# Early u-residual subtractions moved from GPSIMD to VectorE in the routing stage, threaded through the head searches and the start of the gate work

A Trainium2 kernel in raw Bass, reviewed for correctness before it was run.

## The reference

~~~python
import jax, jax.numpy as jnp
from jax import lax
import numpy as np
D_MODEL = 1024
BATCH = 1
SEQ = 512
DEPTH = 1
DEC_BATCH = 8
DEC_SEQ = 4
PAST_LEN = 256
PAGE_SIZE = 128
HEAD_DIM = 64
N_HEADS = 12
ATTN_WIDTH = N_HEADS * HEAD_DIM
CONV_CH = D_MODEL - ATTN_WIDTH
CONV_GROUPS = CONV_CH // HEAD_DIM
CONV_WIDTH = 31
IN_COLS = 3 * ATTN_WIDTH + 2 * CONV_CH
DILATIONS = ((128, 1), (512, 4), (2048, 16))
MAX_WINDOW = 2048
BAND_BLOCK = 128
ROPE_THETA = 10000.0
ATTN_SCALE = HEAD_DIM ** -0.5
NEG_INF = -1e30
N_KEYS = 128
N_EXPERTS = N_KEYS * N_KEYS
PEER_HEADS = 8
PEER_TOPK = 16
D_QUERY = 256
HALF_Q = D_QUERY // 2
PEER_CHUNK = 256
RMS_EPS = 1e-6
LN_EPS = 1e-5
kernel_name = 'hymba_conformer_dilated_peer_step'
def rms_norm(x, g):
    xf = x.astype(jnp.float32)
    y = xf * lax.rsqrt(jnp.mean(xf * xf, axis=-1, keepdims=True) + RMS_EPS)
    return (y * g.astype(jnp.float32)).astype(x.dtype)
def rope(x, pos):
    half = HEAD_DIM // 2
    inv = jnp.power(ROPE_THETA, -jnp.arange(half, dtype=jnp.float32) * (2.0 / HEAD_DIM))
    ang = pos.astype(jnp.float32)[:, None] * inv[None, :]
    cos = jnp.cos(ang)[None, :, None, :]
    sin = jnp.sin(ang)[None, :, None, :]
    xf = x.astype(jnp.float32)
    x1, x2 = xf[..., :half], xf[..., half:]
    return jnp.concatenate([x1 * cos - x2 * sin, x2 * cos + x1 * sin], axis=-1).astype(x.dtype)
def in_projection(h, w_in):
    p = h @ w_in
    lead = p.shape[:-1]
    q = p[..., :ATTN_WIDTH].reshape(lead + (N_HEADS, HEAD_DIM))
    k = p[..., ATTN_WIDTH:2 * ATTN_WIDTH].reshape(lead + (N_HEADS, HEAD_DIM))
    v = p[..., 2 * ATTN_WIDTH:3 * ATTN_WIDTH].reshape(lead + (N_HEADS, HEAD_DIM))
    u = p[..., 3 * ATTN_WIDTH:]
    g = u[..., :CONV_CH] * jax.nn.sigmoid(u[..., CONV_CH:])
    return q, k, v, g
def banded_branch(q, k, v, dil, reach):
    b, s, h, dh = q.shape
    L = s // dil
    n = b * dil
    Q = BAND_BLOCK
    nb = -(-L // Q)
    lp = nb * Q
    def to_sub(t):
        return t.reshape(b, L, dil, h, dh).transpose(0, 2, 1, 3, 4).reshape(n, L, h, dh)
    qs = jnp.pad(to_sub(q), ((0, 0), (0, lp - L), (0, 0), (0, 0))).reshape(n, nb, Q, h, dh)
    def key_blocks(t):
        t = jnp.pad(to_sub(t), ((0, 0), (Q, lp - L), (0, 0), (0, 0))).reshape(n, nb + 1, Q, h, dh)
        return jnp.concatenate([t[:, :-1], t[:, 1:]], axis=2)
    kb = key_blocks(k)
    vb = key_blocks(v)
    qi = jnp.arange(Q)[:, None]
    ki = jnp.arange(2 * Q)[None, :]
    dist = qi + Q - ki
    blk = jnp.arange(nb)[:, None, None]
    valid = (dist >= 0) & (dist <= reach) & (blk * Q - Q + ki >= 0)
    sc = jnp.einsum('nbqhd,nbkhd->nbhqk', qs, kb, preferred_element_type=jnp.float32) * ATTN_SCALE
    sc = jnp.where(valid[None, :, None], sc, NEG_INF)
    m = sc.max(axis=-1)
    p = jnp.exp(sc - m[..., None])
    l = p.sum(axis=-1)
    o = jnp.einsum('nbhqk,nbkhd->nbqhd', p, vb.astype(jnp.float32))
    def from_sub(t):
        t = t.reshape((n, lp) + t.shape[3:])[:, :L]
        t = jnp.swapaxes(t.reshape((b, dil, L) + t.shape[2:]), 1, 2)
        return t.reshape((b, s) + t.shape[3:])
    return from_sub(o), from_sub(jnp.swapaxes(m, 2, 3)), from_sub(jnp.swapaxes(l, 2, 3))
def gathered_branch(q, k_all, v_all, offset, dil, reach):
    t = q.shape[1]
    idx = offset + jnp.arange(t)[:, None] - dil * jnp.arange(reach + 1)[None, :]
    valid = idx >= 0
    idx = jnp.maximum(idx, 0)
    kg = k_all[:, idx]
    vg = v_all[:, idx]
    sc = jnp.einsum('bthd,btrhd->bthr', q, kg, preferred_element_type=jnp.float32) * ATTN_SCALE
    sc = jnp.where(valid[None, :, None, :], sc, NEG_INF)
    m = sc.max(axis=-1)
    p = jnp.exp(sc - m[..., None])
    l = p.sum(axis=-1)
    o = jnp.einsum('bthr,btrhd->bthd', p, vg.astype(jnp.float32))
    return o, m, l
def merge_branches(parts):
    m_all = jnp.stack([pm for _, pm, _ in parts])
    l_all = jnp.stack([pl for _, _, pl in parts])
    o_all = jnp.stack([po for po, _, _ in parts])
    w = jnp.exp(m_all - m_all.max(axis=0))
    den = (w * l_all).sum(axis=0)
    out = (w[..., None] * o_all).sum(axis=0) / den[..., None]
    return out.reshape(out.shape[:2] + (ATTN_WIDTH,))
def conformer_conv(g_hist, conv_w, conv_b, ln_g, ln_b):
    y = lax.conv_general_dilated(g_hist, conv_w[:, None, :].astype(g_hist.dtype), (1,), 'VALID',
                                 dimension_numbers=('NWC', 'WIO', 'NWC'),
                                 feature_group_count=CONV_CH)
    yf = (y + conv_b).astype(jnp.float32)
    mu = jnp.mean(yf, axis=-1, keepdims=True)
    var = jnp.mean(jnp.square(yf - mu), axis=-1, keepdims=True)
    yn = (yf - mu) * lax.rsqrt(var + LN_EPS) * ln_g.astype(jnp.float32) + ln_b.astype(jnp.float32)
    return (yn * jax.nn.sigmoid(yn)).astype(g_hist.dtype)
def peer(x, w_query, keys1, keys2, exp_u, exp_v):
    T, D = x.shape
    nc = -(-T // PEER_CHUNK)
    xs = jnp.pad(x, ((0, nc * PEER_CHUNK - T), (0, 0))).reshape(nc, PEER_CHUNK, D)
    k1 = keys1.astype(jnp.float32)
    k2 = keys2.astype(jnp.float32)
    def chunk_fn(xc):
        q = (xc @ w_query).astype(jnp.float32).reshape(PEER_CHUNK, PEER_HEADS, D_QUERY)
        s1 = jnp.einsum('chk,nk->chn', q[..., :HALF_Q], k1)
        s2 = jnp.einsum('chk,nk->chn', q[..., HALF_Q:], k2)
        v1, i1 = lax.top_k(s1, PEER_TOPK)
        v2, i2 = lax.top_k(s2, PEER_TOPK)
        cand = (v1[..., :, None] + v2[..., None, :]).reshape(PEER_CHUNK, PEER_HEADS, PEER_TOPK * PEER_TOPK)
        sc, ci = lax.top_k(cand, PEER_TOPK)
        e1 = jnp.take_along_axis(i1, ci // PEER_TOPK, axis=-1)
        e2 = jnp.take_along_axis(i2, ci % PEER_TOPK, axis=-1)
        eid = e1 * N_KEYS + e2
        gate = jax.nn.softmax(sc, axis=-1)
        act = jax.nn.gelu(jnp.einsum('chkd,cd->chk', exp_u[eid], xc, preferred_element_type=jnp.float32))
        out = jnp.einsum('chk,chkd->cd', gate * act, exp_v[eid].astype(jnp.float32))
        return out.astype(xc.dtype)
    return lax.map(chunk_fn, xs).reshape(nc * PEER_CHUNK, D)[:T]
def channel_block(x, g, w_query, keys1, keys2, exp_u, exp_v):
    h = rms_norm(x, g)
    y = peer(h.reshape(-1, D_MODEL), w_query, keys1, keys2, exp_u, exp_v)
    return x + y.reshape(x.shape)
def setup_inputs(seed: int = 0) -> dict:
    key = jax.random.key(seed)
    ks = jax.random.split(key, 20)
    w_buf = min(MAX_WINDOW, PAST_LEN)
    def nrm(k, shape, s):
        return s * jax.random.normal(k, shape, jnp.float32)
    return {
        'x_prompt': nrm(ks[0], (BATCH, SEQ, D_MODEL), 1.0),
        'x_sample': nrm(ks[1], (DEC_BATCH, DEC_SEQ, D_MODEL), 1.0),
        'cache_k': nrm(ks[2], (DEPTH, DEC_BATCH, w_buf, N_HEADS, HEAD_DIM), 1.0),
        'cache_v': nrm(ks[3], (DEPTH, DEC_BATCH, w_buf, N_HEADS, HEAD_DIM), 1.0),
        'state_conv': nrm(ks[4], (DEPTH, DEC_BATCH, CONV_WIDTH - 1, CONV_CH), 0.5),
        'norm1_g': 1.0 + nrm(ks[5], (DEPTH, D_MODEL), 0.01),
        'w_in': nrm(ks[6], (DEPTH, D_MODEL, IN_COLS), D_MODEL ** -0.5),
        'conv_w': nrm(ks[7], (DEPTH, CONV_WIDTH, CONV_CH), CONV_WIDTH ** -0.5),
        'conv_b': nrm(ks[8], (DEPTH, CONV_CH), 0.01),
        'conv_ln_g': 1.0 + nrm(ks[9], (DEPTH, CONV_CH), 0.01),
        'conv_ln_b': nrm(ks[10], (DEPTH, CONV_CH), 0.01),
        'w_out': nrm(ks[11], (DEPTH, D_MODEL, D_MODEL), D_MODEL ** -0.5),
        'norm2_g': 1.0 + nrm(ks[12], (DEPTH, D_MODEL), 0.01),
        'w_query': nrm(ks[13], (DEPTH, D_MODEL, PEER_HEADS * D_QUERY), D_MODEL ** -0.5),
        'sub_keys1': nrm(ks[14], (DEPTH, N_KEYS, HALF_Q), HALF_Q ** -0.5),
        'sub_keys2': nrm(ks[15], (DEPTH, N_KEYS, HALF_Q), HALF_Q ** -0.5),
        'expert_u': nrm(ks[16], (DEPTH, N_EXPERTS, D_MODEL), D_MODEL ** -0.5),
        'expert_v': nrm(ks[17], (DEPTH, N_EXPERTS, D_MODEL), 0.5),
        'final_g': 1.0 + nrm(ks[18], (D_MODEL,), 0.01),
    }
def reference(x_prompt, x_sample, cache_k, cache_v, state_conv, norm1_g, w_in, conv_w, conv_b,
              conv_ln_g, conv_ln_b, w_out, norm2_g, w_query, sub_keys1, sub_keys2,
              expert_u, expert_v, final_g):
    bp, s = x_prompt.shape[:2]
    t = x_sample.shape[1]
    w_buf = cache_k.shape[2]
    keep = min(MAX_WINDOW, s)
    pos_p = jnp.arange(s)
    pos_s = PAST_LEN + jnp.arange(t)
    yp, ys = x_prompt, x_sample
    nkp, nvp, ncp, nks, nvs, ncs = [], [], [], [], [], []
    for l in range(DEPTH):
        q, k, v, g = in_projection(rms_norm(yp, norm1_g[l]), w_in[l])
        q = rope(q, pos_p)
        k = rope(k, pos_p)
        attn = merge_branches([banded_branch(q, k, v, dil, win // dil) for win, dil in DILATIONS])
        g_hist = jnp.concatenate([jnp.zeros((bp, CONV_WIDTH - 1, CONV_CH), g.dtype), g], axis=1)
        c = conformer_conv(g_hist, conv_w[l], conv_b[l], conv_ln_g[l], conv_ln_b[l])
        yp = yp + jnp.concatenate([attn.astype(yp.dtype), c], axis=-1) @ w_out[l]
        yp = channel_block(yp, norm2_g[l], w_query[l], sub_keys1[l], sub_keys2[l], expert_u[l], expert_v[l])
        nkp.append(k[:, s - keep:])
        nvp.append(v[:, s - keep:])
        ncp.append(g_hist[:, -(CONV_WIDTH - 1):])
        q, k, v, g = in_projection(rms_norm(ys, norm1_g[l]), w_in[l])
        q = rope(q, pos_s)
        k = rope(k, pos_s)
        k_all = jnp.concatenate([cache_k[l], k], axis=1)
        v_all = jnp.concatenate([cache_v[l], v], axis=1)
        attn = merge_branches([gathered_branch(q, k_all, v_all, w_buf, dil, win // dil)
                               for win, dil in DILATIONS])
        g_hist = jnp.concatenate([state_conv[l], g], axis=1)
        c = conformer_conv(g_hist, conv_w[l], conv_b[l], conv_ln_g[l], conv_ln_b[l])
        ys = ys + jnp.concatenate([attn.astype(ys.dtype), c], axis=-1) @ w_out[l]
        ys = channel_block(ys, norm2_g[l], w_query[l], sub_keys1[l], sub_keys2[l], expert_u[l], expert_v[l])
        nks.append(k)
        nvs.append(v)
        ncs.append(g_hist[:, -(CONV_WIDTH - 1):])
    y_prompt = rms_norm(yp, final_g)
    y_sample = rms_norm(ys, final_g)
    return (y_prompt, y_sample, jnp.stack(nkp), jnp.stack(nvp), jnp.stack(ncp),
            jnp.stack(nks), jnp.stack(nvs), jnp.stack(ncs))
_drawn_inputs = setup_inputs
def setup_inputs(seed=0):
    import zlib
    import numpy as np
    out = dict(_drawn_inputs(seed))
    spreads = {}
    factors = {'norm1_g': 3.192,
     'conv_ln_g': 71.48,
     'conv_ln_b': 69.843,
     'final_g': 190.852,
     'conv_b': 4.051,
     'norm2_g': 22.762}
    for name, (base, spread) in spreads.items():
        noise = np.random.default_rng([zlib.crc32(name.encode()), seed]).standard_normal(out[name].shape)
        drawn = base * np.exp(spread * noise) if base else spread * noise
        out[name] = __import__('jax').numpy.asarray(drawn.astype(out[name].dtype))
    for name, factor in factors.items():
        out[name] = (out[name] * factor).astype(out[name].dtype)
    return out
~~~

## The kernel before

This version passed the check below.

Parts that the change does not touch are left out, as marked.

~~~python
from contextlib import ExitStack
import numpy as np
import concourse.bass as bass
from concourse import mybir
F32 = mybir.dt.float32
F32R = mybir.dt.float32r
BF16 = mybir.dt.bfloat16
U32 = mybir.dt.uint32
ALU = mybir.AluOpType
ACT = mybir.ActivationFunctionType
AX_X = mybir.AxisListType.X
P = 128
D = 1024
KT = D // P
SEQ = 512
DEC_B, DEC_T = 8, 4
NS = DEC_B * DEC_T
T = SEQ + NS
HT = T // 2
TILES = 5
ROWS = [P] * 4 + [NS]
HD, NH = 64, 12
AW = NH * HD
PAIRS = NH // 2
CH = D - AW
TAPS = 31
PAST = 256
CB = 256
NCB = (3 * AW + 2 * CH) // CB
NSK = PAST + NS
GROUP = 4
HALF = PAIRS // 2
HALF_W = HALF * P
SU = 2 * (DEC_B // GROUP)
NEG = -1.0e30
SCALE = HD ** -0.5
RMS_EPS, LN_EPS = 1e-6, 1e-5
DILATIONS = ((128, 1), (512, 4), (2048, 16))
PH, TOPK, NK = 8, 16, 128
SLOTS = PH * TOPK
HT8 = TOPK // 2
TAIL = TOPK + (HT8 - 1) * HT8
SUMS = TAIL + HT8
CG = 4
PARTS, GROUPS = 8, 4
NG = PARTS * GROUPS
PACK = 4
DT = 3 * P
END = P + DT
GT = 4
GB = 32
NB = DT // GB
TB = 8
BATCHES = DT // TB
HOTS = 3
TOP = 229344
SUMS_AT_END = ((0, 0), (0, 1), (1, 0), (1, 1), (4, 0), (4, 1), (2, 0), (2, 1), (3, 0), (3, 1))
EARLY = RING = 32
IN_HEADS = {0: 1, 1: 2, 2: 2, 3: 2, 4: 2, 5: 2, 6: 2, 7: 11}
IN_GATES = EARLY - sum(IN_HEADS.values())
WHOLE = EARLY - IN_GATES
GEL_AT = TOP - RING * DT * 4
assert 0 < IN_GATES < NB - 1 and WHOLE % 2 == 0 and NB % 2 == 0
LEAD = EARLY + 1
V_BUFS = 4
P_BUFS = 4
LAST = 4
ROW_BUFS = 6
FETCHED = SLOTS + PH // PACK * TOPK
U_ENDS = NK - LEAD
COUNTS = [3] * (U_ENDS + 1) + [1] * (NK - U_ENDS - 1 - LAST - 1)
COUNTS = [n + int(i % 16 == 15 and i < U_ENDS) for i, n in enumerate(COUNTS)]
# ... lines 73 to 76 left out
TURN = next(t for t in range(NK) if first_row(t + 1) >= FETCHED)
# ... lines 78 to 93 left out
V_ORDER = (V_BUFS, 1, V_BUFS + 1, 2, 3, 0)
V_WIDE = U_ENDS + 2
# ... lines 96 to 109 left out
SEARCHES = searched(PH, 0)
def rope_tables():
# ... lines 112 to 115 left out
    pos[4, :NS] = PAST + np.tile(np.arange(DEC_T, dtype=np.float32), DEC_B)
# ... lines 117 to 162 left out
DUOS = ((9, 10), (0, 3), (1, 4), (2, 5), (6, 7), (8,))
PLACES = 6
PIECES = 4
HB = CB // 2
UNITS = [(b, i) for b in range(len(DUOS)) for i in range(TILES - 1)]
TAKEN = [[(b, i)] + ([(0, 4)] if (b, i) == (0, 3) else []) + ([(b + 1, 4)] if i == 3 and b + 1 < len(DUOS) else [])
         for b, i in UNITS]
EVICTED = [x for of in TAKEN for x in of]
TURNED = [x for x in EVICTED if x[0] < 4]
ROTATED = [x for x in TURNED if x[0]]
TAPS_AT = [0] * 6 + [2] * 10 + [7] * 4 + [4] * 4
# ... lines 174 to 179 left out
def project(nc, d, s):
    with ExitStack() as ctx:
        sb = lambda n, sh, dt=F32: ctx.enter_context(nc.sbuf_tensor(n, sh, dt))
        sem = lambda n: s.cleared.append(nc.alloc_semaphore("p_" + n)) or s.cleared[-1]
# ... lines 184 to 208 left out
        proj_ps = [ctx.enter_context(nc.psum_tensor(f"proj{b}", [P, 512], F32)) for b in range(3)]
        turn_ps = [ctx.enter_context(nc.psum_tensor(f"turn{b}", [P, 512], F32)) for b in range(3)]
        samp_ps = [ctx.enter_context(nc.psum_tensor(f"samp{b}", [P, 512], F32)) for b in range(2)]
# ... lines 212 to 291 left out
        def _(act):
# ... lines 293 to 346 left out
            for n, (b, i) in enumerate(UNITS):
# ... lines 348 to 352 left out
                for of in TAKEN[n][1:]:
                    if of == (4, 4):
                        act.wait_ge(roped, len(ROTATED))
                    evict(*of)
        @block.gpsimd
        def _(pool):
            nc.gpsimd.memset(qT[HD:P], 0.0).then_inc(halves_zero, 1)
            nc.gpsimd.memset(catT[0:HD, 0:PAIRS], 0.0).then_inc(halves_zero, 1)
            pool.wait_ge(halves_zero, 2)
        @block.vector
        def _(dve):
            nc.vector.memset(gp[:, :, 0:TAPS - 1], 0.0)
            def split_x(k, a, b):
                dve.wait_ge(x_rounded, k + 1 + KT * int(a > 0))
                nc.vector.scalar_tensor_tensor(out=x_low[:, k, a:b], in0=xT[:, k, a:b], scalar=g1[:, k:k + 1],
                                               in1=x_high[:, k, a:b].bitcast(F32), op0=ALU.mult, op1=ALU.subtract
                                               ).then_inc(x_split, 1)
            def split_w(b, n):
# ... lines 371 to 373 left out
                nc.vector.tensor_tensor(of_duo(w_low, b, ks), of_duo(w, b, ks), of_duo(w_high, b, ks).bitcast(F32),
                                        ALU.subtract).then_inc(w_split, 1)
            def square(i):
                dve.wait_ge(xtok_in[i], 16 if i < 4 else 64)
# ... lines 378 to 521 left out
def mix(nc, d, s):
# ... lines 523 to 525 left out
    U = len(units)
    assert U == 4 * NH + SU
    of_sample = [units.index((4, b)) for b in range(SU)]
    NORM_AT, GATE_AT = 32, 49
# ... lines 530 to 539 left out
    RING, DEEP = 2, 4
# ... lines 541 to 546 left out
    with ExitStack() as ctx:
        sb = lambda n, sh, dt=F32: ctx.enter_context(nc.sbuf_tensor(n, sh, dt))
        sem = lambda n: ctx.enter_context(nc.semaphore(n))
# ... lines 550 to 568 left out
        s_ps = [ctx.enter_context(nc.psum_tensor(f"s_ps{b}", [P, 512], F32)) for b in range(3)]
        t_ps = [ctx.enter_context(nc.psum_tensor(f"t_ps{b}", [P, 512], F32)) for b in range(2)]
        o_ps = [ctx.enter_context(nc.psum_tensor(f"o_ps{b}", [P, 512], F32)) for b in range(2)]
        c_ps = ctx.enter_context(nc.psum_tensor("c_ps", [P, 512], F32))
# ... lines 573 to 589 left out
        def _(sp):
# ... lines 591 to 593 left out
            for b in range(SU):
# ... lines 595 to 604 left out
                if b == 1:
                    sp.dma_start(s.wo[:], d.w_out).then_inc(s.wo_in, 16)
        @block.gpsimd
        def _(pool):
            nc.clear_and_free_semaphores(s.cleared)
            nc.gpsimd.memset(qbd[:], 0.0).then_inc(qbd_zero, 1)
            pool.wait_ge(qbd_zero, 1)
            for j in range(PAIRS):
                for hh in range(2):
                    a, r0 = 64 * hh, 8 * (j % HALF) + 4 * hh
                    src = (catT if hh else qT)[a:a + 64, j, SEQ:T]
                    nc.gpsimd.tensor_copy(qbd[a:a + 64, :, j, :, r0:r0 + DEC_T],
                                          src.rearrange("p (b g t) -> p b g t", g=GROUP, t=DEC_T)).then_inc(qbd_ready, 1)
            pool.wait_ge(qbd_ready, 2 * PAIRS)
        @block.tensor
        def _(pe):
# ... lines 621 to 740 left out
        def _(dve):
# ... lines 742 to 810 left out
            def norm_y(step, i):
# ... lines 812 to 825 left out
                if step == 2:
# ... lines 827 to 830 left out
                    nc.vector.tensor_scalar(yn[0:r, i], yt[0:r, i], mv[0:r, i, 0:1], lr[0:r, i:i + 1],
                                            ALU.subtract, ALU.mult).then_inc(centred, 1)
                if step in (3, 4):
                    dve.wait_ge(ln_in, 32)
# ... lines 835 to 862 left out
def route(nc, d, s):
    with ExitStack() as ctx:
# ... lines 865 to 882 left out
        u_region = Region(nc, base.at, GEL_AT)
        u, u_low = u_region.pair("u", "u_low", [P, 2, KT, P])
        u_high = u_region("u_high", [P, 2, KT, P], F32R)
        ident, catT = s.ident, s.catT
        after = Region(nc, s.catT_at, s.catT_at + KT * T * 4)
# ... lines 888 to 891 left out
        sem = lambda n: ctx.enter_context(nc.semaphore(n))
# ... lines 893 to 910 left out
        keyf = sb("keyf", [P, 2, 2, TILES, TOPK])
        tops = late("tops", [P, TILES, PH, TOPK])
        ef = late("ef", [P, 2, TILES, PH, TOPK])
        gsum = late("gsum", [P, TILES, PH])
        shift = late("shift", [P, TILES, PH, TOPK])
        row_f = late("row_f", [P, FETCHED])
        spreads = sb("spreads", [P, PACK, NS])
        banks = [ctx.enter_context(nc.psum_tensor(f"bank{b}", [P, 512], F32)) for b in range(8)]
# ... lines 919 to 938 left out
        GBANKS, SBANKS = 4, 2
        gates_kept = nc.dram_tensor("gates_kept", (NG, P, NB, CG * GB), F32, kind="Internal").ap()
# ... lines 941 to 961 left out
        h_rounded, h_split = sem("h_rounded"), sem("h_split")
        u_rounded, u_split = sem("u_rounded"), sem("u_split")
        early_split = sem("early_split")
        gates_copied = [sem(f"gates_copied{b}") for b in range(2)]
        hot_made, here_made, placed_made = sem("hot_made"), sem("here_made"), sem("placed_made")
# ... lines 967 to 979 left out
        HALVES = 10
        TOPS = 5
        def early_after(n):
            first = sum(IN_HEADS.get(m, 0) for m in range(n))
            return range(first, first + IN_HEADS.get(n, 0))
# ... lines 985 to 988 left out
        def v_piece(t):
            b = v_place(t)
            if b >= V_BUFS:
                view = lambda x: x[:, b - V_BUFS].rearrange("p k e -> p (k e)")
                return view(u), view(u_high), view(u_low)
            return vv[:, b, 0], v_parts[:, b, 1], v_parts[:, b, 0]
        def slot(t):
            return gel[:, t % RING]
        @block.sync
        def _(sp):
# ... lines 999 to 1020 left out
            for q in range(2):
                load_u(q, q % 2)
            for n in range(PH):
                if n + 2 < PH:
                    load_query(n + 2)
                for q in early_after(n):
                    load_u(q + 2, q % 2)
            def load_v(t):
# ... lines 1029 to 1084 left out
        def _(pe):
# ... lines 1086 to 1154 left out
            def activate(q, par, halves=(0, 1)):
                if 0 in halves:
# ... lines 1157 to 1160 left out
                    if q < WHOLE:
                        pe.wait_ge(early_split, q + 1)
                    else:
                        pe.wait_ge(u_split, q - WHOLE + 1)
                    wait(pe, acted, q - 1)
                for k in range(KT // 2 * halves[0], KT // 2 * (halves[-1] + 1)):
                    high, low = h_high[:, k], h_low[:, k]
                    for n, (x, y) in enumerate(((u_high, high), (u_high, low), (u_low, high))):
                        ins = pe.matmul(a_ps[par][:, 0:DT], x[:, par, k], y, start=(k == 0 and n == 0),
                                        stop=(k == KT - 1 and n == 2))
                if 1 in halves:
                    ins.then_inc(a_done, 1)
            def turn_slots():
                pe.wait_ge(decoded, 2 * PH)
                pe.wait_ge(s_taken, TILES * PH)
                for n in range(3):
                    if n == 2:
# ... lines 1178 to 1181 left out
                    ins.then_inc(slot_turned, 1)
            for n in range(PH):
                head(n)
                for q in early_after(n):
                    if q == WHOLE - 2:
                        turn_slots()
# ... lines 1188 to 1233 left out
        def _(act):
# ... lines 1235 to 1253 left out
            def head(n):
                it, hh = n // 2, n % 2
                for half in range(2):
                    b = 2 * hh + half
                    for z in range(2):
# ... lines 1259 to 1261 left out
                        nc.scalar.copy(qh[:, b, z * HT:(z + 1) * HT], banks[2 * half + z][:, 0:HT]).then_inc(q_taken, 1)
                    for q in early_after(n)[half:half + 1]:
                        round_u(q, q % 2)
                for i in range(TILES):
# ... lines 1266 to 1277 left out
            def round_u(q, par):
                act.wait_ge(u_in[par], 16 * (q // 2 + 1))
                nc.scalar.copy(u_high[:, par], u[:, par]).then_inc(u_rounded, 1)
            act.wait_ge(h_taken, 2 * TILES)
            for k in range(KT):
                nc.scalar.copy(h_high[:, k], h2T[:, k, P:END]).then_inc(h_rounded, 1)
            for n in range(PH):
                head(n)
                for z, q in enumerate(early_after(n)[:7]):
                    gelu(q)
                    for q in early_after(n)[z + 2:z + 3]:
                        round_u(q, q % 2)
            act.wait_ge(shifted, 2)
            nc.scalar.activation(tops[:, 0:4], tops[:, 0:4], ACT.Exp)
            nc.scalar.activation(tops[:, 4, PACK - 1::PACK], tops[:, 4, PACK - 1::PACK], ACT.Exp).then_inc(gate_exp, 1)
            def whole(n):
                act.wait_ge(hot_ready, n + 1)
                wait(act, g_done, TB * (n - HOTS + 1))
                nc.scalar.copy(hot[:, n % HOTS].rearrange("p (g t) k -> p g t k", t=2),
                               hot_b[:, n % 2].rearrange("p g k t -> p g t k")).then_inc(hot_made, 1)
            for z, q in enumerate(early_after(PH - 1)[7:-1], 7):
                gelu(q)
                for q in early_after(PH - 1)[z + 2:z + 3]:
                    round_u(q, q % 2)
            whole(0)
# ... lines 1303 to 1328 left out
                wait(act, v_done, t - P_BUFS + 1)
                nc.scalar.copy(p_high[:, t % P_BUFS], slot(t)).then_inc(p_rounded, 1)
            for t in range(-1, NK):
                for what, *at in steps(t):
                    if what == "u":
                        round_u(at[0], at[0] % 2)
                    if what == "a":
                        later_gelu(*at)
                    if what == "p":
                        round_p(*at)
                    if what == "w":
                        round_v(*at)
                    if what == "c":
                        act.wait_ge(row_used, FETCHED)
                        nc.scalar.activation(dots[:], dots[:], ACT.Gelu_apprx_tanh).then_inc(dots_gelu, 1)
            def square(i, n):
                r = ROWS[i]
                z = SUMS_AT_END.index((i, n))
                act.wait_ge(summed, z + 1 if i else 2)
                at = slice(n * 512, (n + 1) * 512)
                out = rows[0:r, z // 2, z % 2 * 512:(z % 2 + 1) * 512]
                nc.scalar.activation(out, back[0:r, i, at], ACT.Square, scale=D ** -0.5,
                                     accum_out=(ss2 if n else ss)[0:r, i:i + 1]).then_inc(end_squared, 1)
            def root(i, n):
                r = ROWS[i]
                act.wait_ge(end_meaned, n + 1)
                act.wait_ge(end_squared, 2 * (n + 1))
                nc.scalar.activation(rt[0:r, i:i + 1], ss2[0:r, i:i + 1], ACT.Sqrt, bias=ss[0:r, i:i + 1]
                                     ).then_inc(end_rooted, 1)
            act.wait_ge(row_used, 2 * FETCHED)
            for i, n in SUMS_AT_END:
                square(i, n)
                if n:
                    root(i, SUMS_AT_END.index((i, 0)) // 2)
        @block.gpsimd
        def _(pool):
            def sums(n, i):
                hh, r = n % 2, P
                pool.wait_ge(half_step, HALVES * (searched(n, i) + 1))
                past = n - 2 if i < 4 else n - PACK
                if past >= 0:
                    pool.wait_ge(top_step, TOPS * (searched(past, i) + 1))
                out = cand[0:r, hh, i]
                for lo, hi, a0, b1 in ((0, TOPK, 0, TOPK), (TOPK, TAIL, 1, HT8), (TAIL, SUMS, HT8, 1)):
                    na = (hi - lo) // b1
                    a = v16[0:r, hh, i, 0, a0:a0 + na].rearrange("p (a o) -> p a o", o=1)
                    b = v16[0:r, hh, i, 1, 0:b1].rearrange("p (o b) -> p o b", o=1)
                    ins = nc.gpsimd.tensor_tensor(out[:, lo:hi].rearrange("p (a b) -> p a b", b=b1),
                                                  spread(a, [r, na, b1]), spread(b, [r, na, b1]), ALU.add)
                ins.then_inc(cand_ready, 1)
            def pick(n):
                hh = n % 2
                for half in range(2):
                    pool.wait_ge(hit_ready, 2 * n + half + 1)
                    for i in range(tiles_of(n)):
                        key = keyf[:, hh, half, i].rearrange("p (k o) -> p k o", o=1)
                        ins = nc.gpsimd.tensor_tensor(hit[:, half, i], hit[:, half, i],
                                                      spread(key, [P, TOPK, TOPK]), ALU.mult)
                    ins.then_inc(picked, 1)
            pool.wait_ge(outed, 2 * TILES)
            nc.gpsimd.memset(y0[:], 0.0).then_inc(y_zero, 1)
            nc.gpsimd.memset(y0s[:], 0.0).then_inc(y_zero, 1)
            for k in range(KT):
                pool.wait_ge(h_rounded, k + 1)
                nc.gpsimd.tensor_tensor(h_low[:, k], h2T[:, k, P:END], h_high[:, k].bitcast(F32), ALU.subtract
                                        ).then_inc(h_split, 1)
            def split_early(q):
                pool.wait_ge(u_rounded, q + 1)
                nc.gpsimd.tensor_tensor(u_low[:, q % 2], u[:, q % 2], u_high[:, q % 2].bitcast(F32), ALU.subtract
                                        ).then_inc(early_split, 1)
            for n in range(PH):
                if n:
                    pick(n - 1)
                for q in early_after(n)[:2]:
                    split_early(q)
                for i in range(tiles_of(n)):
                    sums(n, i)
            for q in early_after(PH - 1)[2:4]:
                split_early(q)
            pick(PH - 1)
            for q in early_after(PH - 1)[4:]:
                split_early(q)
            def fetch_row(r):
                if r == 0:
                    pool.wait_ge(numbered, 1)
                wait(pool, row_used, r - ROW_BUFS + 1)
                pool.sem_inc(buffer_free, 1)
                table = d.v.rearrange("a g c n -> (a g c) n") if r >= FETCHED else d.u_rows
                s_ = r % FETCHED
                nc.gpsimd.indirect_dma_start(rows[:, r % ROW_BUFS], None, table,
                                             bass.IndirectOffsetOnAxis(ap=row_u[:, s_:s_ + 1], axis=0)
                                             ).then_inc(fetched[r % ROW_BUFS], 16)
            pool.wait_ge(g_done, DT)
            for r in range(ROW_BUFS - 1):
                fetch_row(r)
            for t in range(NK):
                for what, *at in steps(t):
                    if what == "d" and at[0] + ROW_BUFS - 1 < 2 * FETCHED:
                        fetch_row(at[0] + ROW_BUFS - 1)
        @block.vector
        def _(dve):
            dve.wait_ge(x_in, 32)
            dve.wait_ge(g2_in, 32)
            dve.wait_ge(iota_in, 16)
            nc.vector.tensor_copy(spreads[0:NS], spread(ident[0:NS, 0:NS].rearrange("p (o t) -> p o t", o=1),
                                                        [NS, PACK, NS])).then_inc(spread_ready, 1)
            nc.vector.tensor_reduce(joins[:], ident[:].rearrange("p (g t) -> p t g", t=NS), AX_X, ALU.add
                                    ).then_inc(joins_ready, 1)
            nc.vector.tensor_copy(place[:], spread(iota[:].rearrange("p (k o) -> p k o", o=1), [P, TOPK, TOPK])
                                  ).then_inc(rows_set, 1)
            def take(i):
                r = ROWS[i]
                for n in range(2):
                    dve.wait_ge(x_turned, 2 * i + n + 1)
                    g = g2[:, 4 * n:4 * n + 4].rearrange("p (k o) -> p k o", o=1)
                    nc.vector.tensor_tensor(h2T[:, 4 * n:4 * n + 4, cols(i)],
                                            banks[4 + 2 * (i % 2) + n][:, 0:4 * r].rearrange("p (k t) -> p k t", t=r),
                                            spread(g, [P, 4, r]), ALU.mult).then_inc(h_taken, 1)
                if i == 0:
                    nc.vector.tensor_tensor(h0[:], xr[:, 0], g2_row[:], ALU.mult).then_inc(h0_ready, 1)
            for i in range(TILES):
                r = ROWS[i]
                for n in range(2):
                    half = slice(n * 512, (n + 1) * 512)
                    if i == 4:
                        dve.wait_ge(joined, 1)
                        more = xr[0:r, 0, half]
                    else:
                        dve.wait_ge(outed, 2 * i + n + 1)
                        more = banks[2 * (i % 2) + n][0:r]
                    nc.vector.tensor_tensor(x1[0:r, i, half], x1[0:r, i, half], more, ALU.add).then_inc(added, 1)
                dve.wait_ge(squared, i + 1)
                nc.vector.tensor_scalar(ss[0:r, i:i + 1], ss[0:r, i:i + 1], 1.0 / D, RMS_EPS, ALU.mult, ALU.add
                                        ).then_inc(meaned, 1)
                dve.wait_ge(rooted, i + 1)
                nc.vector.reciprocal(rt[0:r, i:i + 1], rt[0:r, i:i + 1]).then_inc(inverted, 1)
                if i:
                    take(i - 1)
            take(TILES - 1)
            for n in range(2):
                dve.wait_ge(h0s_spread, n + 1)
                half = slice(n * 512, (n + 1) * 512)
                nc.vector.tensor_tensor(h0s[:, half], banks[6 + n][:], g2_row[:, half], ALU.mult).then_inc(h0s_ready, 1)
            def search(n, i):
                hh, u = n % 2, searched(n, i)
                dve.wait_ge(s_taken, TILES * n + i + 1)
                past = n - 2 if i < 4 else n - PACK
                if past >= 0:
# ... lines 1477 to 1484 left out
                    dve.wait_ge(half_step, base + 1 + half)
                    nc.vector.max_index(key[half][:, 0:8], val[half][:, 0:8], x[half]).then_inc(half_step, 1)
                for half in range(2):
                    dve.wait_ge(half_step, base + 3 + half)
                    nc.vector.match_replace(x[half], val[half][:, 0:8], x[half], -3.0e38).then_inc(half_step, 1)
                for half in range(2):
                    dve.wait_ge(half_step, base + 5 + half)
                    nc.vector.max(val[half][:, 8:16], x[half]).then_inc(half_step, 1)
                for half in range(2):
                    dve.wait_ge(half_step, base + 7 + half)
                    nc.vector.max_index(key[half][:, 8:16], val[half][:, 8:16], x[half]).then_inc(half_step, 1)
            def search_sums(n, i):
                hh, u = n % 2, searched(n, i)
                dve.wait_ge(cand_ready, u + 1)
                x, val, at = cand[:, hh, i], top[:, hh, i], ci[:, hh, i]
                base = TOPS * u
                nc.vector.max(val[:, 0:8], x).then_inc(top_step, 1)
                dve.wait_ge(top_step, base + 1)
                nc.vector.max_index(at[:, 0:8], val[:, 0:8], x).then_inc(top_step, 1)
                dve.wait_ge(top_step, base + 2)
                nc.vector.match_replace(x, val[:, 0:8], x, -3.0e38).then_inc(top_step, 1)
                dve.wait_ge(top_step, base + 3)
                nc.vector.max(val[:, 8:16], x).then_inc(top_step, 1)
                dve.wait_ge(top_step, base + 4)
                nc.vector.max_index(at[:, 8:16], val[:, 8:16], x).then_inc(top_step, 1)
            def split(n):
                hh, m = n % 2, tiles_of(n)
                dve.wait_ge(top_step, TOPS * searched(n, m))
                dve.wait_ge(half_step, HALVES * searched(n, m))
                wait(dve, picked, 2 * (n - 1))
                for half in range(2):
                    nc.vector.tensor_copy(keyf[:, hh, half, 0:m], i16[:, hh, 0:m, half])
                p, row, column = ci[:, hh, 0:m], bits[:, 0, 0:m], bits[:, 1, 0:m]
                term = [terms[:, k, 0:m] for k in range(4)]
                wait(dve, place_step, 6 * n)
                nc.vector.tensor_scalar(row, p, 3, None, ALU.logical_shift_right).then_inc(place_step, 1)
                nc.vector.tensor_scalar(column, p, 7, None, ALU.bitwise_and).then_inc(place_step, 1)
                dve.wait_ge(place_step, 6 * n + 2)
                wait(dve, split_ready, 2 * n)
                nc.vector.tensor_scalar(term[0], row, 1.0, 0.0, ALU.subtract, ALU.max).then_inc(place_step, 1)
                nc.vector.scalar_tensor_tensor(out=term[1], in0=p, scalar=float(TAIL), in1=column,
                                               op0=ALU.is_ge, op1=ALU.mult).then_inc(place_step, 1)
                nc.vector.scalar_tensor_tensor(out=term[2], in0=p, scalar=float(TAIL), in1=column,
                                               op0=ALU.is_lt, op1=ALU.mult).then_inc(place_step, 1)
                nc.vector.tensor_scalar(term[3], row, 1.0, 8.0, ALU.is_equal, ALU.mult).then_inc(place_step, 1)
                dve.wait_ge(place_step, 6 * n + 6)
                for half in range(2):
                    nc.vector.tensor_tensor(cab[:, hh, half, 0:m], term[2 * half], term[2 * half + 1], ALU.add
                                            ).then_inc(split_ready, 1)
                nc.vector.tensor_copy(tops[:, 0:m, n], top[:, hh, 0:m]).then_inc(tops_kept, 1)
            def hits(n):
                hh = n % 2
                for half in range(2):
                    dve.wait_ge(split_ready, 2 * (n + 1))
                    wait(dve, decoded, 2 * (n - 1) + half + 1)
                    for i in range(tiles_of(n)):
                        slot = cab[:, hh, half, i].rearrange("p (o j) -> p o j", o=1)
                        ins = nc.vector.tensor_tensor(hit[:, half, i], spread(slot, [P, TOPK, TOPK]),
                                                      place[:], ALU.is_equal)
                    ins.then_inc(hit_ready, 1)
            def decode(n):
                m = tiles_of(n)
                for half in range(2):
                    dve.wait_ge(picked, 2 * n + half + 1)
                    nc.vector.tensor_reduce(ef[:, half, 0:m, n], hit[:, half, 0:m].rearrange("p i k j -> p i j k"), AX_X,
                                            ALU.add).then_inc(decoded, 1)
            def head(n):
                m = tiles_of(n)
                for i in range(m):
                    search(n, i)
                    if i:
                        search_sums(n, i - 1)
                search_sums(n, m - 1)
                split(n)
                if n:
                    decode(n - 1)
                hits(n)
            dve.wait_ge(rows_set, 1)
            for n in range(PH):
                head(n)
            decode(PH - 1)
            dve.wait_ge(tops_kept, PH)
            packs = slice(PACK - 1, None, PACK)
            for i in range(4):
                ins = nc.vector.tensor_tensor(shift[:, i], tops[:, i], spread(tops[:, i, :, 0:1], [P, PH, TOPK]), ALU.subtract)
            ins.then_inc(gate_step, 1)
            nc.vector.tensor_tensor(shift[:, 4, packs], tops[:, 4, packs],
                                    spread(tops[:, 4, packs, 0:1], [P, PH // PACK, TOPK]), ALU.subtract).then_inc(gate_step, 1)
            dve.wait_ge(gate_step, 1)
            nc.vector.tensor_copy(tops[:, 0:4], shift[:, 0:4]).then_inc(shifted, 1)
            dve.wait_ge(gate_step, 2)
            nc.vector.tensor_copy(tops[:, 4, packs], shift[:, 4, packs]).then_inc(shifted, 1)
            dve.wait_ge(decoded, 2 * PH)
            flat = lambda x: x.rearrange("p h k -> p (h k)")
            nc.vector.scalar_tensor_tensor(out=row_f[:, 0:SLOTS], in0=flat(ef[:, 0, 0]), scalar=float(NK),
                                           in1=flat(ef[:, 1, 0]), op0=ALU.mult, op1=ALU.add).then_inc(row_step, 1)
            nc.vector.scalar_tensor_tensor(out=row_f[:, SLOTS:].rearrange("p (h k) -> p h k", k=TOPK),
                                           in0=ef[:, 0, 4, packs], scalar=float(NK), in1=ef[:, 1, 4, packs],
                                           op0=ALU.mult, op1=ALU.add).then_inc(row_step, 1)
            dve.wait_ge(iota_f_in, 16)
            dve.wait_ge(half_step, HALVES * SEARCHES)
            nc.vector.tensor_copy(count[:], spread(iota_f[:].rearrange("p (k o) -> p k o", o=1), [P, NK, 2])
                                  ).then_inc(keys_made, 1)
            dve.wait_ge(gate_exp, 1)
            nc.vector.tensor_reduce(gsum[:, 0:4], tops[:, 0:4], AX_X, ALU.add).then_inc(gate_step, 1)
            nc.vector.tensor_reduce(gsum[:, 4, packs], tops[:, 4, packs], AX_X, ALU.add).then_inc(gate_step, 1)
            dve.wait_ge(gate_step, 3)
            nc.vector.reciprocal(gsum[:, 0:4], gsum[:, 0:4]).then_inc(gate_step, 1)
            dve.wait_ge(gate_step, 4)
            nc.vector.reciprocal(gsum[:, 4, packs], gsum[:, 4, packs]).then_inc(gate_step, 1)
            dve.wait_ge(gate_step, 5)
            for i in range(4):
                inv = gsum[:, i].rearrange("p (h o) -> p h o", o=1)
                ins = nc.vector.tensor_tensor(tops[:, i], tops[:, i], spread(inv, [P, PH, TOPK]), ALU.mult)
            ins.then_inc(gates, 1)
            dve.wait_ge(gate_step, 6)
            inv = gsum[:, 4, packs].rearrange("p (h o) -> p h o", o=1)
            nc.vector.tensor_tensor(w0[:, SLOTS:].rearrange("p (h k) -> p h k", k=TOPK), tops[:, 4, packs],
                                    spread(inv, [P, PH // PACK, TOPK]), ALU.mult).then_inc(gates, 1)
            dve.wait_ge(gates, 1)
            nc.vector.tensor_copy(w0[:, 0:SLOTS], flat(tops[:, 0]))
            for n, dst in enumerate((e1b, e2b)):
                dve.wait_ge(slot_turned, n + 1)
                nc.vector.tensor_copy(dst[:], banks[n][:, 0:DT]).then_inc(keys_made, 1)
            dve.wait_ge(slot_turned, 3)
            nc.vector.tensor_copy(wT[:], banks[2][:, 0:DT]).then_inc(slot_taken, 1)
            dve.wait_ge(slot_taken, 1)
            dve.wait_ge(keys_made, 3)
            dve.wait_ge(row_step, 2)
            nc.vector.tensor_scalar(row_u[:], row_f[:], 1.0, None, ALU.mult).then_inc(numbered, 1)
            dve.wait_ge(numbered, 1)
            def for_batch(x, n):
                x = x[:, n * TB:(n + 1) * TB].rearrange("p (g o t) -> p g o t", o=1, t=2)
                return spread(x, [P, TB // 2, NK, 2])
            counts = spread(count[:].rearrange("p (o k) t -> p o k t", o=1), [P, TB // 2, NK, 2])
            def low(part, whole, high, rounded, value):
                dve.wait_ge(rounded, value)
                return nc.vector.tensor_tensor(part, whole, high.bitcast(F32), ALU.subtract)
            def split_u(q, par):
                low(u_low[:, par], u[:, par], u_high[:, par], u_rounded, q + 1).then_inc(u_split, 1)
            for n in range(BATCHES):
                if n % (GB // TB) == 2 and n // (GB // TB) in range(1, IN_GATES + 2):
                    split_u(WHOLE + n // (GB // TB) - 1, (n // (GB // TB) - 1) % 2)
                wait(dve, hot_made, n - 1)
                nc.vector.tensor_tensor(hot_b[:, n % 2], counts, for_batch(e1b, n), ALU.is_equal
                                        ).then_inc(hot_ready, 1)
                wait(dve, placed_made, n)
                nc.vector.tensor_tensor(here[:], counts, for_batch(e2b, n), ALU.is_equal).then_inc(here_made, 1)
                wait(dve, g_done, TB * (n - HOTS + 1))
                dve.wait_ge(here_made, n + 1)
                w = wT[:, n * TB:(n + 1) * TB].rearrange("p (g t o) -> p g t o", t=2, o=1)
                nc.vector.tensor_tensor(placed[:, n % HOTS].rearrange("p (g t) k -> p g t k", t=2),
                                        here[:].rearrange("p g k t -> p g t k"),
                                        spread(w, [P, TB // 2, 2, NK]), ALU.mult).then_inc(placed_made, 1)
            def split_v(t):
                x, high, rest = v_piece(t)
                low(rest, x, high, v_rounded, t + 1).then_inc(v_split, 1)
            def split_p(t):
                wait(dve, v_done, t - P_BUFS + 1)
                low(p_low[:, t % P_BUFS], slot(t), p_high[:, t % P_BUFS], p_rounded, t + 1).then_inc(p_split, 1)
            def multiply(t):
                g, c = divmod(t, CG)
                if g == 0:
                    for b in range(2):
                        dve.wait_ge(gates_copied[b], 16 * (NB // 2))
                elif g > 1:
# ... lines 1651 to 1736 left out
def build(nc, d):
    with ExitStack() as ctx:
        def kept(stack, name, shape, dt=F32):
            return stack.enter_context(nc.sbuf_tensor(name, shape, dt))
# ... lines 1741 to 1744 left out
        with ExitStack() as first:
# ... lines 1746 to 1754 left out
            s["pmask_in"] = ctx.enter_context(nc.semaphore("pmask_in"))
# ... lines 1756 to 1758 left out
            s["wo_in"] = ctx.enter_context(nc.semaphore("wo_in"))
            mix(nc, d, s)
        route(nc, d, s)
def kernel(x_prompt, x_sample, cache_k, cache_v, state_conv, norm1_g, w_in, conv_w, conv_b,
# ... lines 1763 to 1770 left out
    given = {
# ... lines 1772 to 1789 left out
        "g2": c(f(norm2_g)[0].reshape(KT, P).T),
        "w_q": c(f(w_query)[0].reshape(KT, P, 2 * PH, P).transpose(2, 1, 0, 3)),
        "keysT": c(np.stack([f(sub_keys1)[0].T, f(sub_keys2)[0].T], 1)),
        "uT": c(f(expert_u)[0].reshape(NK, NK, KT, P).transpose(1, 3, 2, 0)),
# ... lines 1794 to 1797 left out
        "iota": np.tile(np.arange(NK, dtype=np.float32), (P, 1)),
# ... lines 1799 to 1808 left out
    for name, a in given.items():
        d[name] = nc.dram_tensor(f"in_{name}", a.shape, F32, kind="ExternalInput").ap()
    for name, shape in outs.items():
        d[name] = nc.dram_tensor(name, shape, F32, kind="ExternalOutput").ap()
    d["x1"] = nc.dram_tensor("x1_kept", (T, D), F32, kind="Internal").ap()
# ... lines 1814 to 1822 left out
~~~

## The change

The low-order residuals of the first 24 expert-u pieces, `u - u_high`, are now computed by VectorE instead of GPSIMD. This leaves GPSIMD's head loop with only the candidate sums and picks, and puts a two-input elementwise subtraction on the engine better suited to it. Each head splits its first two pieces before its searches. The eleven pieces of the last head are spread between tile searches, the slot split, the decodes and the row numbering, so that TensorE's early activations keep being fed while VectorE does the top-k work.

~~~diff
--- before.py
+++ after.py
@@ -1391,24 +1391,14 @@
             for k in range(KT):
                 pool.wait_ge(h_rounded, k + 1)
                 nc.gpsimd.tensor_tensor(h_low[:, k], h2T[:, k, P:END], h_high[:, k].bitcast(F32), ALU.subtract
                                         ).then_inc(h_split, 1)
-            def split_early(q):
-                pool.wait_ge(u_rounded, q + 1)
-                nc.gpsimd.tensor_tensor(u_low[:, q % 2], u[:, q % 2], u_high[:, q % 2].bitcast(F32), ALU.subtract
-                                        ).then_inc(early_split, 1)
             for n in range(PH):
                 if n:
                     pick(n - 1)
-                for q in early_after(n)[:2]:
-                    split_early(q)
                 for i in range(tiles_of(n)):
                     sums(n, i)
-            for q in early_after(PH - 1)[2:4]:
-                split_early(q)
             pick(PH - 1)
-            for q in early_after(PH - 1)[4:]:
-                split_early(q)
             def fetch_row(r):
                 if r == 0:
                     pool.wait_ge(numbered, 1)
                 wait(pool, row_used, r - ROW_BUFS + 1)
@@ -1547,23 +1537,38 @@
                 for half in range(2):
                     dve.wait_ge(picked, 2 * n + half + 1)
                     nc.vector.tensor_reduce(ef[:, half, 0:m, n], hit[:, half, 0:m].rearrange("p i k j -> p i j k"), AX_X,
                                             ALU.add).then_inc(decoded, 1)
+            def split_early(z):
+                for q in early_after(PH - 1)[z:z + 1]:
+                    dve.wait_ge(u_rounded, q + 1)
+                    nc.vector.tensor_tensor(u_low[:, q % 2], u[:, q % 2], u_high[:, q % 2].bitcast(F32), ALU.subtract
+                                            ).then_inc(early_split, 1)
             def head(n):
                 m = tiles_of(n)
+                for q in early_after(n)[:2]:
+                    dve.wait_ge(u_rounded, q + 1)
+                    nc.vector.tensor_tensor(u_low[:, q % 2], u[:, q % 2], u_high[:, q % 2].bitcast(F32), ALU.subtract
+                                            ).then_inc(early_split, 1)
                 for i in range(m):
                     search(n, i)
                     if i:
                         search_sums(n, i - 1)
+                    if n == PH - 1:
+                        split_early(2 + i)
                 search_sums(n, m - 1)
                 split(n)
+                if n == PH - 1:
+                    split_early(2 + TILES)
                 if n:
                     decode(n - 1)
                 hits(n)
             dve.wait_ge(rows_set, 1)
             for n in range(PH):
                 head(n)
+            split_early(3 + TILES)
             decode(PH - 1)
+            split_early(4 + TILES)
             dve.wait_ge(tops_kept, PH)
             packs = slice(PACK - 1, None, PACK)
             for i in range(4):
                 ins = nc.vector.tensor_tensor(shift[:, i], tops[:, i], spread(tops[:, i, :, 0:1], [P, PH, TOPK]), ALU.subtract)
@@ -1580,8 +1585,9 @@
                                            in1=flat(ef[:, 1, 0]), op0=ALU.mult, op1=ALU.add).then_inc(row_step, 1)
             nc.vector.scalar_tensor_tensor(out=row_f[:, SLOTS:].rearrange("p (h k) -> p h k", k=TOPK),
                                            in0=ef[:, 0, 4, packs], scalar=float(NK), in1=ef[:, 1, 4, packs],
                                            op0=ALU.mult, op1=ALU.add).then_inc(row_step, 1)
+            split_early(5 + TILES)
             dve.wait_ge(iota_f_in, 16)
             dve.wait_ge(half_step, HALVES * SEARCHES)
             nc.vector.tensor_copy(count[:], spread(iota_f[:].rearrange("p (k o) -> p k o", o=1), [P, NK, 2])
                                   ).then_inc(keys_made, 1)
~~~

## The check

The check is the build for the chip, then a run in the instruction-level simulator with its race detector on. The run must end, and the outputs must be finite and agree with the reference within bounds. The ways it can end:

A. it passes
B. a data race: two accesses to the same memory (SBUF, PSUM or DRAM) that nothing orders, a PSUM bank conflict among them
C. a semaphore race: a wait that different increments can meet, or an increment or clear that is not ordered with a wait and can change what the wait sees
D. deadlock or hang: instructions wait on each other for ever, whether the build finds the cycle, the simulator stops, or the run times out
E. NaN or inf turns up in an output or on the way
F. wrong values: finite, but they differ from the reference by more than the check allows
G. a read of memory that was never written or still holds another tile's data, or an access out of bounds
H. the build refuses the kernel: no space, an operand or instruction that the hardware rules do not allow, or a check of the builder such as low-precision accumulation
I. the chip stops the program with an error

## The review, before the run

**Coverage.** `IN_HEADS` sums to 24, so `WHOLE` is 24. `early_after(7)` is `range(13, 24)`, eleven pieces. The sample tile runs only on heads 3 and 7, as `packs` and `n - PACK` show, so `tiles_of(7)` is 5. In the last head VectorE takes indices 0 and 1 first, 2 to 6 after the tile searches, and 7 after `split(n)`. Indices 8, 9 and 10 follow at `split_early(3 + TILES)`, `(4 + TILES)` and `(5 + TILES)`. Every piece is split once and in order, so `early_split` still means q + 1 for TensorE's `pe.wait_ge(early_split, q + 1)`.

**Data ordering.** `u_low[q % 2]` was last read by the matmuls of q - 2. VectorE waits for `u_rounded` at q + 1. ScalarE rounds q only after `gelu(q - 2)` in its own order, and that gelu consumes the finished activation. The old GPSIMD code relied on the same chain. The later `split_u` writes to the same buffers follow it too. Operands, shapes and dtypes are unchanged, and all operands span the same 128 partitions. No new race or numerical change is visible.

**Heads 0 to 6.** VectorE blocks at the top of `head(n)` for one or two rounded pieces. ScalarE makes those inside its `head(n)`, right after the `qh` copies. They depend on pieces split in the previous head, so this order can proceed.

**Last head, indices 2 to 8.** After `head(7)` ScalarE runs `for z, q in enumerate(early_after(n)[:7])`: a gelu of index z, then `round_u` of index z + 2. With z from 0 to 6 it rounds indices 2 to 8. Each gelu needs a piece VectorE has already split. For example, index 8 (q = 21) is rounded after the gelu of index 6, which VectorE split after tile 4. GPSIMD's `sums` and `pick` wait only on search and hit steps that VectorE has already issued or will still reach. These indices pass.

**Last head, index 9: the place deserving the least trust.** After `decode(PH - 1)`, VectorE calls `split_early(4 + TILES)`, which is index 9, q = 22. It executes `dve.wait_ge(u_rounded, q + 1)`, needing 23.

ScalarE's count before the exponentials is 13 from heads 0 to 6, 2 from inside `head(7)` and 7 from the loop above. That makes 22. Its next instruction is `act.wait_ge(shifted, 2)`, ahead of both `ACT.Exp` calls. Index 9 is rounded only in the following loop, `enumerate(early_after(PH - 1)[7:-1], 7)`, at z = 7 after `gelu` of index 7.

`shifted` is incremented only by VectorE's two `tensor_copy` instructions into `tops`. Both come after `split_early(4 + TILES)` in VectorE's stream. VectorE therefore waits for the 23rd rounding, and ScalarE waits for `shifted` before it can do that rounding.

No other engine can break the cycle. SyncE only loads `u`. TensorE waits for the 23rd split to activate q = 22. GPSIMD ends its head work and waits on `g_done`, which needs the gate batches that VectorE never reaches.

The old placement had no such cycle. GPSIMD could block on index 9 while VectorE went on to produce `shifted`. Index 10, placed after `row_f`, waits for 24. It would be legal only if ScalarE could pass the exponentials first, and the stall at index 9 comes before that.

**Other classes.** No allocation changes, and the moved instruction is the same form `split_u` already uses on VectorE. The stalled stream stops before `out_y` is formed, and the run cannot end, so wrong values cannot come first. The hidden `load_u` waits could hide a race, but `early_split` keeps its meaning.

Chances: A 2%, B 2%, C 1%, D 92%, E 0.5%, F 1%, G 0.5%, H 0.5%, I 0.5%.

Forecast: D

## The result

The version deadlocked.

~~~text
DeadlockException: Deadlock detected!
simulate(): machine quiescent with 34 timeline(s) still parked — deadlock:
  core 0 I-12210: parked on SemWait { wait: SyncWait { sync_type: semaphore, id: 132, ant_name: Some("shifted"), wait_mode: sem_ge_imm, wait_value: Some(2), wait_reg: None }, receive_overhead_ns: 8 }
  core 0 I-12211: parked on DeviceAcquire { device: Engine { engine: Activation, component: WAIT_STAGE }, role: OTHER, parts: DeviceParts { mask: 65535, mode: 0 } }
  core 0 I-12213: parked on DeviceAcquire { device: Engine { engine: Activation, component: WAIT_STAGE }, role: OTHER, parts: DeviceParts { mask: 65535, mode: 0 } }
  core 0 I-12215: parked on DeviceAcquire { device: Engine { engine: Activation, component: WAIT_STAGE }, role: OTHER, parts: DeviceParts { mask: 65535, mode: 0 } }
  core 0 I-12217: parked on DeviceAcquire { device: Engine { engine: Activation, component: WAIT_STAGE }, role: OTHER, parts: DeviceParts { mask: 65535, mode: 0 } }
  core 0 I-12219: parked on DeviceAcquire { device: Engine { engine: Activation, component: WAIT_STAGE }, role: OTHER, parts: DeviceParts { mask: 65535, mode: 0 } }
  core 0 I-12221: parked on DeviceAcquire { device: Engine { engine: Activation, component: WAIT_STAGE }, role: OTHER, parts: DeviceParts { mask: 65535, mode: 0 } }
  core 0 I-12223: parked on DeviceAcquire { device: Engine { engine: Activation, component: WAIT_STAGE }, role: OTHER, parts: DeviceParts { mask: 65535, mode: 0 } }
  core 0 I-12225: parked on DeviceAcquire { device: Engine { engine: Activation, component: WAIT_STAGE }, role: OTHER, parts: DeviceParts { mask: 65535, mode: 0 } }
  core 0 I-12231: parked on DeviceAcquire { device: Engine { engine: Activation, component: ISSUE_QUEUE }, role: OTHER, parts: DeviceParts { mask: 65535, mode: 0 } }
  core 0 I-14031: parked on SemWait { wait: SyncWait { sync_type: semaphore, id: 186, ant_name: Some("g_done"), wait_mode: sem_ge_imm, wait_value: Some(384), wait_reg: None }, receive_overhead_ns: 8 }
  core 0 I-17025: parked on SemWait { wait: SyncWait { sync_type: semaphore, id: 194, ant_name: Some("u_rounded"), wait_mode: sem_ge_imm, wait_value: Some(23), wait_reg: None }, receive_overhead_ns: 7 }
  core 0 I-17027: parked on DeviceAcquire { device: Engine { engine: DVE, component: WAIT_STAGE }, role: OTHER, parts: DeviceParts { mask: 65535, mode: 0 } }
  core 0 I-17028: parked on DeviceAcquire { device: Engine { engine: DVE, component: WAIT_STAGE }, role: OTHER, parts: DeviceParts { mask: 65535, mode: 0 } }
[cut]
~~~

## The repair

A later version passed the same check. Against the failing version:

~~~diff
--- before.py
+++ after.py
@@ -1561,42 +1561,42 @@
                     split_early(2 + TILES)
                 if n:
                     decode(n - 1)
                 hits(n)
             dve.wait_ge(rows_set, 1)
             for n in range(PH):
                 head(n)
             split_early(3 + TILES)
             decode(PH - 1)
-            split_early(4 + TILES)
             dve.wait_ge(tops_kept, PH)
             packs = slice(PACK - 1, None, PACK)
             for i in range(4):
                 ins = nc.vector.tensor_tensor(shift[:, i], tops[:, i], spread(tops[:, i, :, 0:1], [P, PH, TOPK]), ALU.subtract)
             ins.then_inc(gate_step, 1)
             nc.vector.tensor_tensor(shift[:, 4, packs], tops[:, 4, packs],
                                     spread(tops[:, 4, packs, 0:1], [P, PH // PACK, TOPK]), ALU.subtract).then_inc(gate_step, 1)
             dve.wait_ge(gate_step, 1)
             nc.vector.tensor_copy(tops[:, 0:4], shift[:, 0:4]).then_inc(shifted, 1)
             dve.wait_ge(gate_step, 2)
             nc.vector.tensor_copy(tops[:, 4, packs], shift[:, 4, packs]).then_inc(shifted, 1)
             dve.wait_ge(decoded, 2 * PH)
             flat = lambda x: x.rearrange("p h k -> p (h k)")
             nc.vector.scalar_tensor_tensor(out=row_f[:, 0:SLOTS], in0=flat(ef[:, 0, 0]), scalar=float(NK),
                                            in1=flat(ef[:, 1, 0]), op0=ALU.mult, op1=ALU.add).then_inc(row_step, 1)
             nc.vector.scalar_tensor_tensor(out=row_f[:, SLOTS:].rearrange("p (h k) -> p h k", k=TOPK),
                                            in0=ef[:, 0, 4, packs], scalar=float(NK), in1=ef[:, 1, 4, packs],
                                            op0=ALU.mult, op1=ALU.add).then_inc(row_step, 1)
-            split_early(5 + TILES)
+            split_early(4 + TILES)
             dve.wait_ge(iota_f_in, 16)
             dve.wait_ge(half_step, HALVES * SEARCHES)
             nc.vector.tensor_copy(count[:], spread(iota_f[:].rearrange("p (k o) -> p k o", o=1), [P, NK, 2])
                                   ).then_inc(keys_made, 1)
+            split_early(5 + TILES)
             dve.wait_ge(gate_exp, 1)
             nc.vector.tensor_reduce(gsum[:, 0:4], tops[:, 0:4], AX_X, ALU.add).then_inc(gate_step, 1)
             nc.vector.tensor_reduce(gsum[:, 4, packs], tops[:, 4, packs], AX_X, ALU.add).then_inc(gate_step, 1)
             dve.wait_ge(gate_step, 3)
             nc.vector.reciprocal(gsum[:, 0:4], gsum[:, 0:4]).then_inc(gate_step, 1)
             dve.wait_ge(gate_step, 4)
             nc.vector.reciprocal(gsum[:, 4, packs], gsum[:, 4, packs]).then_inc(gate_step, 1)
             dve.wait_ge(gate_step, 5)
             for i in range(4):
~~~

## Which parts matter

Each of these was run through the same check:

- only the part of the repair at lines 1570 to 1570 (from `split_early(4 + TILES)`) of the failing version: read memory that it had not written, or went out of bounds ("RuntimeError: Attempt to read data for sbuf tensor u_low_3415 (id: 75) accessed memory that's potentially conflicting with /   - u_3416 (line 152, ")
- only the part of the repair at lines 1589 to 1589 (from `split_early(5 + TILES)`) of the failing version: deadlocked, as before
- only the part of the repair at lines 1594 to 1594 (from `dve.wait_ge(gate_exp, 1)`) of the failing version: deadlocked, as before
- the repair without its part at lines 1570 to 1570 (from `split_early(4 + TILES)`) of the failing version: deadlocked, as before
- the repair without its part at lines 1589 to 1589 (from `split_early(5 + TILES)`) of the failing version: failed with a data race ("RaceCondition: Single-core race (core 0) / READ(u_3416) without proper synchronization with prior op WRITE(u_low_3415) which is DVE instruction #1253, but this READ is only synchronized with DVE instructions through #1250. / Prior Instruction I-17038 : DVE TensorTensor wait:S[u_rounded]>=24 out=[dt.float32r@u_low_3415_set+1024:[[2048, 128], [1, 1024]]] in=[dt.float32@u_3416_set+1024:[[2048, 128], [1, 1024]], dt.float32@u_high_3417_set+1024:[[2048, 128], [1, 1024]]] op=AluOpType.subtract  update:S[early_split]++1")
- the repair without its part at lines 1594 to 1594 (from `dve.wait_ge(gate_exp, 1)`) of the failing version: deadlocked, as before

## Why

The fault is the placement of `split_early(4 + TILES)` directly after `decode(PH - 1)` in VectorE's stream.

`EARLY` is 32 and `IN_HEADS` sums to 24, so `WHOLE` is 24. `early_after(PH - 1)` is `range(13, 24)`, and its index 4 + `TILES` = 9 is q = 22. The call runs `dve.wait_ge(u_rounded, q + 1)`, a wait for 23.

ScalarE, in code order, rounds:
- 13 pieces in heads 0 to 6;
- 2 more inside the last head;
- indices 2 to 8 in the loop over `early_after(n)[:7]`, which is 7 more, 22 in all.

It then reaches `act.wait_ge(shifted, 2)`, the two `ACT.Exp` calls, and only afterwards the loop over `early_after(PH - 1)[7:-1]`. That loop's first trip (z = 7) rounds index 9, the 23rd.

VectorE, in code order, runs `decode(PH - 1)`, then the wait for 23, then the subtractions into `shift`, and only then the two `tensor_copy` instructions that increment `shifted`. So VectorE waits for a rounding that lies behind ScalarE's wait, and ScalarE waits for increments that lie behind VectorE's wait.

The tool shows both ends: I-12210 parked on `shifted` at 2 and I-17025 parked on `u_rounded` at 23. Later instructions of both engines are held at their wait stages, and I-12231 at ScalarE's issue queue. The park on `g_done` at 384 matches `pool.wait_ge(g_done, DT)`, with `DT` = 384. It is a consequence: the gate batches come later in VectorE's stream.

The part of the repair at line 1570, which deletes the early call, breaks the cycle. Every run that left that call in place deadlocked: each of the other two parts alone, and the repair without line 1570. With only line 1570 changed, the run got past the deadlock and failed on a read of `u_low` conflicting with `u`. Index 9 was then never split, but index 10's increment made the 23rd `early_split`, which would satisfy the wait meant for q = 22. The message fits `u` and `u_low` sharing storage, as `u_region.pair("u", "u_low", ...)` suggests.

The other two parts keep every piece split exactly once.
- Without line 1589, index 10 is split at both places and index 9 at none. The race names a read of `u` after a write of `u_low` by a split waiting for `u_rounded` 24. The second, in-place split of index 10 is the likely reader, though the printed text does not name it.
- Without line 1594, index 10 is never split, so `early_split` stops at 23 while `pe.wait_ge(early_split, q + 1)` for q = 23 needs 24. That run also deadlocked; its parked list is not shown, so this second cause is read from the code.

The repair is a cure. Index 9 now comes after both `shifted` increments in VectorE's stream. Index 10 comes later still but before the wait on `gate_exp`, which ScalarE increments before rounding either piece.

The evidence does not settle whether index 10 had to move. Calling `split_early(4 + TILES)` and then `split_early(5 + TILES)` at line 1589 would keep the count and the order (not run). No line moved by the repair lies outside the three parts.

## On a chip

The same hang should occur on the chip: the Trainium skill's page "Debugging Trainium Hangs" lists an unsatisfiable set of semaphore waits as a cause of a kernel hang, and "TensorE: Matmul & The Clock Gate" gives ScalarE and VectorE strict first-in, first-out queues, so neither engine can reach past its wait. The execute would then end at the runtime's timeout; no chip run is shown.

## The review in hindsight

The review was right in the letter and the cause. The deciding step was counting ScalarE's roundings, "13 from heads 0 to 6, 2 from inside `head(7)` and 7 from the loop above. That makes 22", and finding that the next instruction waits on `shifted`. It then placed both `shifted` increments after `split_early(4 + TILES)`. The parked `shifted` 2 and `u_rounded` 23 are those two waits.

One supporting claim was looser than the code. "TensorE waits for the 23rd split to activate q = 22" skips `turn_slots()`, which runs first when `q == WHOLE - 2`, and which is partly left out above. Where TensorE stood is not shown in the cut log; the cycle does not depend on it.

The data section also checked `u_low` without remarking that `u_region.pair("u", "u_low", ...)` appears to give it storage with `u`. With shared storage a skipped split leaves bytes of `u` to be read as `u_low`, and a repeated one subtracts from bytes already overwritten; the failures of two of the partial runs fit this. It did not affect this version, where each piece is split once.

## What to carry to other kernels

When work moves from one engine to another, its waits move too: list, in code order, what the receiving engine produces after each moved wait, and check that the producer it waits for does not need any of that first. Count the producer's increments up to its next wait on the receiving engine; a moved wait above that count (23 against 22 here) closes a cycle if the receiving engine makes the increments that the producer needs there only after the moved wait. When shifting the calls, keep each piece done exactly once, because a counting semaphore can be met by a different piece: here a run with one split skipped ended in a conflicting read, and a run with one skipped and one repeated ended in a race.
